# A change to a kernel

A Trainium2 kernel in raw Bass. Each change is traced through the code before it is run; then its result is given, and at the end why.

## The inputs

From the reference program:

~~~python
D_MODEL = 1024
BATCH = 1
SEQ = 1024
DEPTH = 1
DEC_BATCH = 8
DEC_SEQ = 4
PAST_LEN = 2048
PAGE_SIZE = 128
HEAD_DIM = 64
MIX_WIDTH = D_MODEL
DIFF_HEADS = MIX_WIDTH // (4 * HEAD_DIM)
DIFF_WIDTH = DIFF_HEADS * 2 * HEAD_DIM
DIL_WIDTH = MIX_WIDTH - DIFF_WIDTH
DIL_HEADS = DIL_WIDTH // HEAD_DIM
DIL_CONFIGS = ((128, 1), (512, 4), (2048, 16))
MAX_WINDOW = max(w for w, _ in DIL_CONFIGS)
PROJ_WIDTH = 3 * DIFF_WIDTH + 3 * DIL_WIDTH
ROPE_THETA = 10000.0
ATTN_SCALE = HEAD_DIM ** -0.5
Q_BLOCK = 128
N_KEYS = 128
N_EXPERTS = N_KEYS * N_KEYS
PEER_HEADS = 8
PEER_QDIM = 256
PEER_TOPK = 16
PEER_BLOCK = 128
NORM_EPS = 1e-6
SUBLN_EPS = 1e-5
NEG_INF = -1e30
kernel_name = "hymba_diffattn_dilated_peer_adaln_step"
_drawn_inputs = setup_inputs
def setup_inputs(seed: int = 0) -> dict:
    key = jax.random.key(seed)
    ks = jax.random.split(key, 24)
    f32 = jnp.float32
    n_pages = PAST_LEN // PAGE_SIZE
    n_used = DEC_BATCH * n_pages
    n_pool = n_used + max(1, n_used // 4)
    win_buf = min(MAX_WINDOW, PAST_LEN)
    def nrm(k, shape, s=1.0):
        return jax.random.normal(k, shape, f32) * s
    page_table = jax.random.permutation(ks[6], n_pool)[:n_used].reshape(DEC_BATCH, n_pages).astype(jnp.int32)
    return {
        "x_prompt": nrm(ks[0], (BATCH, SEQ, D_MODEL)),
        "x_sample": nrm(ks[1], (DEC_BATCH, DEC_SEQ, D_MODEL)),
        "cache_k_diff": nrm(ks[2], (DEPTH, n_pool, PAGE_SIZE, DIFF_HEADS, 2 * HEAD_DIM)),
        "cache_v_diff": nrm(ks[3], (DEPTH, n_pool, PAGE_SIZE, DIFF_HEADS, 2 * HEAD_DIM)),
        "state_k_win": nrm(ks[4], (DEPTH, DEC_BATCH, win_buf, DIL_HEADS, HEAD_DIM)),
        "state_v_win": nrm(ks[5], (DEPTH, DEC_BATCH, win_buf, DIL_HEADS, HEAD_DIM)),
        "page_table": page_table,
        "c_prompt": nrm(ks[7], (BATCH, D_MODEL)),
        "c_sample": nrm(ks[8], (DEC_BATCH, D_MODEL)),
        "ada_w": nrm(ks[9], (DEPTH, D_MODEL, 6 * D_MODEL), D_MODEL ** -0.5),
        "ada_b": nrm(ks[10], (DEPTH, 6 * D_MODEL), 0.01),
        "norm_attn_g": 1.0 + nrm(ks[11], (DEPTH, D_MODEL), 0.01),
        "norm_ffn_g": 1.0 + nrm(ks[12], (DEPTH, D_MODEL), 0.01),
        "w_in": nrm(ks[13], (DEPTH, D_MODEL, PROJ_WIDTH), D_MODEL ** -0.5),
        "w_o": nrm(ks[14], (DEPTH, MIX_WIDTH, D_MODEL), MIX_WIDTH ** -0.5),
        "diff_lambda": nrm(ks[15], (DEPTH, 4, HEAD_DIM), 0.1),
        "diff_subln_g": 1.0 + nrm(ks[16], (DEPTH, 2 * HEAD_DIM), 0.01),
        "peer_wq": nrm(ks[17], (DEPTH, D_MODEL, PEER_HEADS * PEER_QDIM), D_MODEL ** -0.5),
        "peer_keys": nrm(ks[18], (DEPTH, PEER_HEADS, 2, N_KEYS, PEER_QDIM // 2), (PEER_QDIM // 2) ** -0.5),
        "peer_u": nrm(ks[19], (DEPTH, N_EXPERTS, D_MODEL), D_MODEL ** -0.5),
        "peer_v": nrm(ks[20], (DEPTH, N_EXPERTS, D_MODEL), PEER_HEADS ** -0.5),
        "final_norm_g": 1.0 + nrm(ks[21], (D_MODEL,), 0.01),
    }
def setup_inputs(seed=0):
    import zlib
    import numpy as np
    out = dict(_drawn_inputs(seed))
    spreads = {}
    factors = {'ada_b': 3.217,
     'norm_attn_g': 6.442,
     'norm_ffn_g': 23.991,
     'diff_subln_g': 38.915,
     'final_norm_g': 29.862}
    for name, (base, spread) in spreads.items():
        noise = np.random.default_rng([zlib.crc32(name.encode()), seed]).standard_normal(out[name].shape)
        drawn = base * np.exp(spread * noise) if base else spread * noise
        out[name] = __import__('jax').numpy.asarray(drawn.astype(out[name].dtype))
    for name, factor in factors.items():
        out[name] = (out[name] * factor).astype(out[name].dtype)
    return out
~~~

## The kernel

This version passes the check below. Parts that the changes do not touch are left out, as marked.

~~~python
import math
from contextlib import ExitStack
import concourse.bass as bass
import numpy as np
from concourse import mybir
ACT = mybir.ActivationFunctionType
ALU = mybir.AluOpType
AX = mybir.AxisListType
F32 = mybir.dt.float32
F32R = mybir.dt.float32r
U32 = mybir.dt.uint32
I32 = mybir.dt.int32
ds = bass.ds
P = 128
D = 1024
KC = D // P
TP = 1024
NT = TP // P
NSEQ, SQ = 8, 4
TS = NSEQ * SQ
T = TP + TS
GROUP = 512
PROJ = 6 * GROUP
HD = 64
CH = GROUP // P
PAST = 2048
PAGES = PAST // P
NCOND = 1 + NSEQ
# ... lines 29 to 33 left out
NK = 128
PH = 8
TOPK = 16
NHC = 2 * PH
SHIFT1, SCALE1, GATE1, SHIFT2, SCALE2, GATE2 = range(6)
ND = 5
DT = ND * P
NBD, WD = 2, DT // 2
GTK = T - DT
GP = NT - ND
# ... lines 44 to 61 left out
def host_tables():
    half = HD // 2
# ... lines 64 to 75 left out
    row, part = np.arange(P) % SQ, np.arange(P) // TS
    keys = part[:, None] * (PAST // (P // TS)) + np.arange(PAST // (P // TS))[None, :]
    late = np.where(part[:, None] == P // TS - 1, PAST + np.arange(SQ)[None, :], 4 * PAST)
# ... lines 79 to 82 left out
    return {
# ... lines 84 to 88 left out
        "t_gsel": np.tile(np.eye(TS, dtype=np.float32), (P // TS, 1)),
# ... lines 90 to 93 left out
def project(nc, io, keep):
    ORDER = (5, 4, 2, 1, 0, 3)
    ROPE = (4, 1, 0, 3)
    UNITS = 6 * (NT + 1)
    BANKS = 4
    RAW = 3
    HALF = KC // 2
# ... lines 101 to 107 stand in the diff
        def sb(name, shape, dt=F32):
            return ctx.enter_context(nc.sbuf_tensor(name, shape, dt))
        xT = keep.OT
        hi = sb("p_hi", [P, KC, T], F32R)
        lo = sb("p_lo", [P, KC, T], F32R)
        whi = sb("p_whi", [P, 2, KC, GROUP], F32R)
        wlo = sb("p_wlo", [P, 2, KC, GROUP], F32R)
        raw = sb("p_raw", [P, RAW, HALF * GROUP])
        work = sb("p_work", [P, 2, T])
        rstd = sb("p_rstd", [P, T])
        cT = sb("p_cT", [P, KC, NCOND])
# ... lines 119 to 131 stand in the diff
        rope = room[:, (RING + 2) * GROUP:(RING + 2) * GROUP + (NT + 1) * 2 * HD].rearrange("p (i n) -> p i n", n=2 * HD)
        pj = ctx.enter_context(nc.psum_tensor("p_pj", [P, BANKS, GROUP], F32))
        pT = ctx.enter_context(nc.psum_tensor("p_pT", [P, 512], F32))
        pM = ctx.enter_context(nc.psum_tensor("p_pM", [P, GROUP], F32))
        pX = ctx.enter_context(nc.psum_tensor("p_pX", [P, CH, P], F32))
        small_in = nc.alloc_semaphore("p_small_in")
        rope_in = nc.alloc_semaphore("p_rope_in")
        x_in = [nc.alloc_semaphore(f"p_x_in{k}") for k in range(KC)]
        raw_in = [nc.alloc_semaphore(f"p_raw_in{u}") for u in range(RAW)]
# ... lines 141 to 156 left out
        whi_done = nc.alloc_semaphore("p_whi_done")
        wlo_done = nc.alloc_semaphore("p_wlo_done")
        h_done = nc.alloc_semaphore("p_h_done")
        hi_done = nc.alloc_semaphore("p_hi_done")
        lo_done = nc.alloc_semaphore("p_lo_done")
        late_done = nc.alloc_semaphore("p_late_done")
# ... lines 163 to 168 stand in the diff
        stored = [nc.alloc_semaphore(f"p_stored{u}") for u in range(RING)]
        tail = nc.alloc_semaphore("p_tail")
        dve = Steps(nc, "p_dve")
        ks = {1: "k_diff", 2: "v_diff", 4: "k_win", 5: "v_win"}
        loads = [("w", n) for n in range(2)]
        for phase in range(PHASES):
            loads += [("ada", KC * phase + k) for k in range(KC)] + [("w", 2 * phase + 2 + n) for n in range(2)]
        loads += [("w", n) for n in range(2 * PHASES + 2, 12)]
        place = {what: n for n, what in enumerate(loads)}
        def own_of(n):
            return slice(CUT * n, CUT * (n + 1))
        def group(n):
            return ORDER[n // (NT + 1)]
        def tile(n):
            return n % (NT + 1)
        def part(n):
# ... lines 185 to 190 stand in the diff
            return n + 1 - ropes(n)
        with nc.Block() as block:
            @block.sync
            def _(sp):
                def wait_slot(n):
                    if n >= RAW:
                        kind, m = loads[n - RAW]
                        if kind == "ada":
# ... lines 199 to 204 stand in the diff
                    g, half = ORDER[m // 2], m % 2
                    rows_of = io["w_in"][0, half * HALF * P:(half + 1) * HALF * P, g * GROUP:(g + 1) * GROUP]
                    sp.dma_start(raw[:, n % RAW].rearrange("p (k n) -> p k n", k=HALF),
                                 rows_of.rearrange("(k p) n -> p k n", p=P)).then_inc(raw_in[n % RAW], 16)
                def load_ada(m):
                    n = place["ada", m]
                    wait_slot(n)
                    phase, k = m // KC, m % KC
                    sp.dma_start(raw[:, n % RAW], io["ada_w"][0, k * P:(k + 1) * P, phase * BLOCKS * P:(phase + 1) * BLOCKS * P]
                                 ).then_inc(raw_in[n % RAW], 16)
# ... lines 215 to 233 left out
                sp.dma_start(names[0:NMOD, :], io["ada_b"][0].rearrange("(k p) -> k p", p=P)).then_inc(small_in, 16)
                for n, g in enumerate(("norm_attn_g", "norm_ffn_g")):
                    sp.dma_start(names[NMOD + n * KC:NMOD + (n + 1) * KC, :],
                                 io[g][0].rearrange("(k p) -> k p", p=P)).then_inc(small_in, 16)
                sp.dma_start(names[NMOD + 2 * KC:NMOD + 3 * KC, :],
                             io["final_norm_g"].rearrange("(k p) -> k p", p=P)).then_inc(small_in, 16)
                sp.dma_start(names[NMOD + 3 * KC:NMOD + 3 * KC + 1, :], io["diff_subln_g"]).then_inc(small_in, 16)
                sp.dma_start(lam, io["diff_lambda"]).then_inc(small_in, 16)
# ... lines 242 to 247 stand in the diff
                    load_w(m)
                for m in range(KC):
                    load_ada(m)
# ... lines 251 to 256 stand in the diff
                for n in range(UNITS):
# ... lines 258 to 264 stand in the diff
                    for gi in range(3, 6):
                        if n in range((NT + 1) * (gi - 1) + 2, (NT + 1) * (gi - 1) + 4):
                            load_w(2 * gi + n - (NT + 1) * (gi - 1) - 2)
                    store(n)
                    if n == 2 * (NT + 1) + RING:
                        for m, name in ((NT, "v_win_sample"), (2 * NT + 1, "k_win_sample")):
                            sp.wait_ge(stored[m % RING], 16 * transfers(m))
# ... lines 272 to 279 left out
            def _(act):
                def split_w(m):
                    n = place["w", m]
                    act.wait_ge(raw_in[n % RAW], 16 * (n // RAW) + 16)
                    gi, half = m // 2, m % 2
                    if gi >= 2:
                        act.wait_ge(proj_done, (NT + 1) * (gi - 1))
                    nc.scalar.activation(whi[:, gi % 2, half * HALF:(half + 1) * HALF],
                                         raw[:, n % RAW].rearrange("p (k n) -> p k n", k=HALF), ACT.Copy).then_inc(whi_done, 1)
                def row(phase):
# ... lines 290 to 293 left out
                    nc.scalar.activation(mrow[:], pM[:], ACT.Copy).then_inc(row_out, 1)
                act.wait_ge(small_in, 16 * NSMALL)
# ... lines 296 to 298 left out
                act.wait_ge(turned, 1)
                for k in range(KC):
                    act.wait_ge(x_in[k], 16)
# ... lines 302 to 313 stand in the diff
                        nc.scalar.activation(hi[:, k, own], work[:, k % 2, own], ACT.Identity,
# ... lines 315 to 323 stand in the diff
                            act.wait_ge(stored[n % RING], 16 * transfers(n - RING))
                        nc.scalar.activation(rows[part(n), n % RING], pj[part(n), n % BANKS], ACT.Copy).then_inc(v_rows, 1)
                    for phase in range(1, PHASES):
                        if n == ADA_AT[phase] + KC:
                            row(phase)
# ... lines 329 to 332 left out
            def _(pe):
                def chunk(m):
# ... lines 335 to 339 left out
                    for j in range(4):
                        mm = nc.tensor.matmul(pM[32 * j:32 * j + NCOND, :], cT[:, k, :],
                                              raw[:, n % RAW, j * GROUP:(j + 1) * GROUP], start=(k == 0),
                                              stop=(k == KC - 1), skip_group_check=True)
                    mm.then_inc(ada_used, 1)
                def turn_row(phase):
                    pe.wait_ge(row_out, phase + 1)
                    if phase:
                        pe.wait_ge(mod_out, phase)
# ... lines 349 to 354 stand in the diff
                        pe.wait_ge(wlo_done, 2 * gi + 2)
                    if n >= BANKS:
                        if group(n - BANKS) in ROPE:
                            pe.wait_ge(rope_read, ropes(n - BANKS))
                        else:
# ... lines 360 to 365 stand in the diff
                            pe.wait_ge(lo_done, KC * (i // 4) + k + 1)
                        if gi == 0 and i == NT and k == 0:
                            pe.wait_ge(late_lo, 1)
                        mm = split_product(nc, pj[:, n % BANKS], hi[:, k, cols], lo[:, k, cols], whi[:, gi % 2, k],
                                           wlo[:, gi % 2, k], k == 0, k == KC - 1)
                    mm.then_inc(proj_done, 1)
# ... lines 372 to 381 left out
                for k in range(KC):
                    pe.wait_ge(squared, k + 1)
                    for b in range(NBK):
                        mm = nc.tensor.matmul(pj[:, b, 0:W], keep.ones[:], work[:, k % 2, b * W:(b + 1) * W],
                                              start=(k == 0), stop=(k == KC - 1), skip_group_check=True)
                    mm.then_inc(summed, 1)
                for m in range(KC):
                    chunk(m)
# ... lines 390 to 395 stand in the diff
                        if n == ADA_AT[phase] + KC:
                            turn_row(phase)
            @block.vector
            def _(v):
                def params(phase):
                    v.wait_ge(row_turned, phase + 1)
# ... lines 402 to 470 left out
                nc.vector.tensor_copy(cT[:], pT[:, 0:KC * NCOND].rearrange("p (k s) -> p k s", k=KC)).then_inc(turned_out, 1)
                nc.vector.tensor_copy(keep.param[:], pT[:, 128:128 + NMOD + 3 * KC + 1]).then_inc(turned_out, 1)
                v.wait_ge(lam_all, 1)
                step(v, dve, nc.vector.tensor_copy(keep.neglam[:], pT[:, 256:257]))
# ... lines 475 to 480 stand in the diff
                v.wait_ge(root_done, 1)
                step(v, dve, nc.vector.reciprocal(rstd[:], rstd[:]))
# ... lines 483 to 500 left out
            def _(pool):
                def low_w(m):
                    n = place["w", m]
                    pool.wait_ge(whi_done, m + 1)
                    gi, half = m // 2, m % 2
# ... lines 506 to 513 stand in the diff
WIN_SHARE = (PAST - SQ) // WIN_SHARES
assert WIN_SHARES * WIN_SHARE == PAST - SQ
def copy_window(eng, io, t, j):
# ... lines 517 to 525 left out
def prompt_attn(nc, io, keep):
    NB = NT
# ... lines 528 to 530 left out
    BANKS = 2
    with ExitStack() as ctx:
        def sb(name, shape, dt=F32):
            return ctx.enter_context(nc.sbuf_tensor(name, shape, dt))
# ... lines 535 to 538 left out
        S = sb("a_S", [P, LEAD, 2, TP])
        A = sb("a_A", [P, 2, 2, TP])
        AT = sb("a_AT", [P, 2, 2, NB, P])
# ... lines 542 to 545 left out
        pS = ctx.enter_context(nc.psum_tensor("a_pS", [P, 2, TP], F32))
        pT = ctx.enter_context(nc.psum_tensor("a_pT", [P, BANKS, 4, P], F32))
        pO = ctx.enter_context(nc.psum_tensor("a_pO", [P, 2, 512], F32))
# ... lines 549 to 558 left out
        mixed = nc.alloc_semaphore("a_mixed")
# ... lines 560 to 577 left out
        with nc.Block() as block:
# ... lines 579 to 595 left out
            def _(pe):
# ... lines 597 to 607 left out
                def scores(t):
# ... lines 609 to 614 left out
                    for c0 in range(0, w, 512):
                        c1 = min(w, c0 + 512)
                        for s in range(2):
                            rows = slice(HD * s, HD * s + HD)
                            mm = nc.tensor.matmul(pS[:, s, c0:c1], qkT[rows, j % 2, 0, i * P:(i + 1) * P],
# ... lines 620 to 631 left out
                def mix(t):
# ... lines 633 to 638 left out
                    for k in range(i + 1):
                        if units(j) == 1:
                            mm = nc.tensor.matmul(pO[:, t % 2, 0:P], vv[:, j % 2, k], AT[:, t % 2, 0, k], start=(k == 0),
                                                  stop=(k == i))
                        else:
                            for s in range(2):
                                rows = slice(HD * s, HD * s + HD)
                                mm = nc.tensor.matmul(pO[rows, t % 2, 0:P], vv[:, j % 2, k, rows], AT[:, t % 2, s, k],
# ... lines 647 to 749 left out
W = T // NBK
# ... lines 751 to 753 left out
def sample_attn(nc, io, keep):
    R = 2 * CH * SQ
# ... lines 756 to 761 left out
        def sb(name, shape, dt=F32):
            return ctx.enter_context(nc.sbuf_tensor(name, shape, dt))
        bias = sb("s_bias", [P, 2, SW])
        gsel = sb("s_gsel", [P, R])
# ... lines 766 to 770 left out
        S = sb("s_S", [P, SW])
# ... lines 772 to 788 left out
        pT = pR[:, 2].rearrange("p (q n) -> p q n", q=PB)
# ... lines 790 to 792 left out
        small_in = nc.alloc_semaphore("s_small_in")
# ... lines 794 to 984 left out
    BANKS = 4
# ... lines 986 to 989 left out
        def sb(name, shape, dt=F32):
            return ctx.enter_context(nc.sbuf_tensor(name, shape, dt))
        whi = sb("o_whi", [P, KC, KC, P], F32R)
        wlo = sb("o_wlo", [P, KC, KC, P], F32R)
        raw = sb("o_raw", [P, 2, KC, P])
        sq = sb("o_sq", [P, 2, WIDE])
        part = sb("o_part", [P, 2, WIDE])
        hg = sb("o_hg", [P, 2, OWN])
        rstd = sb("o_rstd", [P, WIDE])
        late = sb("o_late", [P, KC, TS])
# ... lines 1000 to 1004 left out
        pj = ctx.enter_context(nc.psum_tensor("o_pj", [P, BANKS, 512], F32))
# ... lines 1006 to 1017 left out
        whi_done = nc.alloc_semaphore("o_whi_done")
        wlo_done = nc.alloc_semaphore("o_wlo_done")
# ... lines 1020 to 1088 left out
                def split_w(n):
                    act.wait_ge(wo_in[n % 2], 16 * (n // 2) + 16)
                    nc.scalar.activation(whi[:, n], raw[:, n % 2], ACT.Copy).then_inc(whi_done, 1)
# ... lines 1092 to 1156 left out
                def low_w(n):
                    pool.wait_ge(whi_done, n + 1)
                    nc.gpsimd.tensor_tensor(wlo[:, n], raw[:, n % 2], whi[:, n], ALU.subtract).then_inc(wlo_done, 1)
# ... lines 1160 to 1314 left out
def peer_route(nc, io, keep):
    HALF = P // 2
    GT = 4
    SLOTS = 4
# ... lines 1319 to 1321 left out
    NGT = P // GT
    GROUPS = NGT // 2
    ORDER = list(range(ND)) + [NT] + list(range(ND, NT))
# ... lines 1325 to 1332 left out
    WIDE = (GTK, DT)
# ... lines 1334 to 1336 left out
    with ExitStack() as ctx:
        def sb(name, shape, dt=F32):
            return ctx.enter_context(nc.sbuf_tensor(name, shape, dt))
# ... lines 1340 to 1348 left out
        place = sb("r_place", [P, PH, TOPK], U32)
        part = sb("r_part", [P, 4, PH * TOPK], U32)
# ... lines 1351 to 1366 left out
        S = spare[:, at0 + 2 * DT:at0 + 4 * DT].rearrange("p (u i n) -> p u i n", u=2, i=ND)
# ... lines 1368 to 1374 left out
        pS = ctx.enter_context(nc.psum_tensor("q_pS", [P, 3, 4, NK], F32))
        pq = pG[:].rearrange("p s t n -> p s (t n)").rearrange("p (u b) n -> p u b n", u=2)
        EARLY = NQ
# ... lines 1378 to 1380 left out
        uu = nc.alloc_sbuf_tensor_at("r_u", [P, 2, KC, P], F32, offset=keep.g_at)[:]
        kept_turned = nc.alloc_sbuf_tensor_at("r_kept", [P, ND - 2, 3 * P], F32, offset=keep.g_at + 4 * 2 * D)[:]
        pout = nc.alloc_sbuf_tensor_at("r_pout", [P, 2, DT], F32, offset=keep.g_at + 4 * KC * GTK)[:]
        uh, ul = wh, wl
        pa = pS[:, 0:2].rearrange("p u t n -> p u (t n)")
        wq_in = [nc.alloc_semaphore(f"q_wq_in{u}") for u in range(2)]
        u_in = [nc.alloc_semaphore(f"r_u_in{u}") for u in range(2)]
        uh_done = nc.alloc_semaphore("r_uh_done")
        ul_done = nc.alloc_semaphore("r_ul_done")
# ... lines 1390 to 1431 left out
        def half_at(n):
            return next(g for g in range(ND * NGT) if made_by(g) >= PER_HALF * (n + 1))
        with nc.Block() as block:
            @block.sync
            def _(sp):
# ... lines 1437 to 1461 left out
                def load_u(e):
                    if e >= 2:
                        sp.wait_ge(ul_done, e - 1)
                    sp.dma_start(uu[:, e % 2], io["peer_ut"][CQ * e]).then_inc(u_in[e % 2], 16)
                def store_p(e):
                    sp.wait_ge(p_out, NBD * e + NBD)
                    sp.dma_start(io["s_p"][e], pout[:, e % 2]).then_inc(p_stored[e % 2], 16)
                load(0)
                sp.wait_ge(queried, 2 * NHC)
                for e in range(2):
                    load_u(e)
                for done in range(ND * NGT):
                    for n in range(1, LATE):
# ... lines 1475 to 1488 stand in the diff
            def _(v):
                def rows(i, g):
                    pickT = pickTs[:, i % 2]
                    v.wait_ge(pick_out, i + 1)
                    if NGT * i + g >= SLOTS:
                        v.wait_ge(spread, NGT * i + g - SLOTS + 1)
# ... lines 1495 to 1710 left out
                def split_u(e):
                    act.wait_ge(u_in[e % 2], 16 * (e // 2) + 16)
                    if e >= 2:
                        act.wait_ge(dotted, NBD * (e - 2) + NBD)
                    nc.scalar.activation(uh[:, e % 2], uu[:, e % 2], ACT.Copy).then_inc(uh_done, 1)
# ... lines 1716 to 1760 left out
            def _(pool):
# ... lines 1762 to 1769 left out
                def low_u(e):
                    pool.wait_ge(uh_done, e + 1)
                    nc.gpsimd.tensor_tensor(ul[:, e % 2], uu[:, e % 2], uh[:, e % 2], ALU.subtract).then_inc(ul_done, 1)
                for i in range(ND):
                    pickT = pickTs[:, i % 2]
                    pool.wait_ge(pick_out, i + 1)
                    for q in range(NGT // SLOTS):
                        g0 = SLOTS * q
                        done = NGT * i + g0
# ... lines 1779 to 1801 left out
            def _(pe):
                def queries(x):
# ... lines 1804 to 1807 left out
                    if x >= NHC:
                        for k in range(KC):
                            mm = split_product(nc, pq[:, u, 0, 0:GTK], wh[:, u, k], wl[:, u, k], keep.hi_g[:, k],
                                               keep.lo_g[:, k], k == 0, k == KC - 1)
                    else:
                        for b in range(NBD):
                            cols = slice(b * WD, (b + 1) * WD)
                            for k in range(KC):
                                mm = split_product(nc, pq[:, u, b, 0:WD], wh[:, u, k], wl[:, u, k], keep.hi_d[:, k, cols],
                                                   keep.lo_d[:, k, cols], k == 0, k == KC - 1)
                    mm.then_inc(queried, 1)
                def scores(x):
# ... lines 1820 to 1825 left out
                    for i in range(ND if x < NHC else GP + 1):
                        w = P if x < NHC or i < GP else TS
                        mm = nc.tensor.matmul(pS[0:w, u if i < 4 else 2, i % 4], qT[:, u, i * P:i * P + w], keysT[:, c],
# ... lines 1829 to 1866 left out
                for i in range(ND):
                    for g in range(NGT):
                        u, done = g % SLOTS, NGT * i + g
# ... lines 1870 to 1884 left out
                        if i == 0 and g == 2 * SLOTS:
                            pe.wait_ge(pick_out, 1)
                            turn(ND - 1)
CQ = 4
NQ = NK // CQ
# ... lines 1890 to 1902 stand in the diff
        act_out = sb("e_act", [P, 2, WD])
        dots = sb("e_dots", [P, RING])
        gel = sb("e_gel", [P, RING])
        wts = sb("e_wts", [P, RING])
        vh = sb("e_vh", [P, CQ, D], F32R)
        vl = sb("e_vl", [P, CQ, D], F32R)
        ph = sb("e_ph", [P, CQ, DT], F32R)
        pl = sb("e_pl", [P, CQ, DT], F32R)
        uv = sb("e_uv", [P, RING, 2 * D])
        G = keep.rest[:, 0:4 * DT].rearrange("p (u h n) -> p u h n", u=2, h=2 * ND)
# ... lines 1913 to 1925 stand in the diff
        early_in = nc.alloc_semaphore("e_early_in")
        h_in = nc.alloc_semaphore("e_h_in")
        uh_done = nc.alloc_semaphore("e_uh_done")
        ul_done = nc.alloc_semaphore("e_ul_done")
# ... lines 1930 to 1938 left out
        h_ready = nc.alloc_semaphore("e_h_ready")
# ... lines 1940 to 1942 left out
        row_added = nc.alloc_semaphore("e_row_added")
        grow_done = nc.alloc_semaphore("e_grow_done")
        grow_out = nc.alloc_semaphore("e_grow_out")
        held = nc.alloc_semaphore("e_held")
        uview = io["peer_ut"]
        vview = io["peer_uv"].rearrange("(c e) d -> c e d", e=NK)[:, :, D:2 * D]
# ... lines 1949 to 1955 stand in the diff
        def dots_of(j):
            return None if j and j % 2 == 0 else (j + 1) // 2 if j + 1 < 2 * STEPS else None
# ... lines 1958 to 1962 left out
        def tile_of(s):
            return min(s // P, GP)
        def first_of(s):
            return s % P == 0 and s // P <= GP
        def last_of(s):
            return s == STEPS - 1 or (s % P == P - 1 and s // P < GP)
        with nc.Block() as block:
            @block.sync
# ... lines 1971 to 1985 stand in the diff
                    sp.dma_start(G[:, q], gview[ds(2 * i + c // 2, 1)].rearrange("a p n t -> (a p) n t")).then_inc(g_in[q], 16)
                def load_v(i, c):
                    sp.wait_ge(vl_done, CQ * i + c - 1)
                    sp.dma_start(vv[:, c % 2], row(vview, CQ * i + c)).then_inc(v_in[c % 2], 16)
# ... lines 1990 to 2012 stand in the diff
            def _(pe):
                pe.sem_inc(p_done, 2)
                pe.sem_inc(added, SUMS)
                def dot(i, half, c):
                    u = (UQ * half + c - 1) % 2
                    pe.wait_ge(uh_done, UQ * i + c)
# ... lines 2019 to 2054 left out
                with pe.Fori(0, NQ // 2) as j:
                    for half in range(2):
                        for c in range(1, CQ):
                            dot(2 * j + half, half, c)
                        out(2 * j + half)
# ... lines 2060 to 2069 stand in the diff
                        act.wait_ge(summed, OUTS * (c // CQ))
                    nc.scalar.activation(vh[:, c % CQ], vv[:, c % 2], ACT.Copy).then_inc(vh_done, 1)
                def gelus(i, m):
                    n = DOTS * i + m
                    c, b = m // NBD, m % NBD
# ... lines 2075 to 2084 left out
                    if i:
                        act.wait_ge(summed, OUTS * i)
                    nc.scalar.activation(ph[:, c, b * WD:(b + 1) * WD], act_out[:, m % 2], ACT.Copy).then_inc(ph_done, 1)
                def h_load(t):
                    act.dma_start(hrow, io["s_h"][t]).then_inc(h_in, 16)
# ... lines 2090 to 2098 stand in the diff
                    nc.scalar.activation(gel[:, r], dots[:, r], ACT.Gelu).then_inc(row_gelu, 1)
                    act.wait_ge(row_gelu, s + 1)
                    nc.scalar.activation(wts[:, r], gel[:, r], ACT.Copy, scale=keep.g_w[:, s:s + 1]).then_inc(row_weighed, 1)
                def gathers(i, slot):
                    for j in share(slot):
                        s = dots_of(NR * i + j)
                        if s is not None:
# ... lines 2106 to 2122 stand in the diff
                    act.wait_ge(keep.g_stored[n], 16 * ND)
                h_load(0)
                h_copy(0)
                for i in range(NQ):
                    for m in range(DOTS):
                        gelus(i, m)
                        if m in V_AT:
# ... lines 2130 to 2137 stand in the diff
            def _(v):
                def row_dot(s):
                    r = s % RING
                    v.wait_ge(uv_in[r], 16 * (s // RING) + 16)
                    if first_of(s):
                        v.wait_ge(h_ready, tile_of(s) + 1)
# ... lines 2144 to 2190 left out
                for i in range(NQ):
                    for m in range(DOTS):
                        weigh(i, m)
                    for n in range(OUTS):
                        add(i, n)
                        gathers(i, share(DOTS + n))
            @block.gpsimd
# ... lines 2198 to 2204 stand in the diff
                def low_p(i, m):
                    n, c, b = DOTS * i + m, m // NBD, m % NBD
                    cols = slice(b * WD, (b + 1) * WD)
                    pool.wait_ge(ph_done, n + 1)
                    nc.gpsimd.tensor_tensor(pl[:, c, cols], act_out[:, m % 2], ph[:, c, cols], ALU.subtract).then_inc(pl_done, 1)
# ... lines 2210 to 2228 left out
                for i in range(NQ):
                    for m in range(DOTS):
                        if m == 3:
                            low_u(UQ * i + 2)
                        if m in V_AT:
                            low_v(CQ * i + V_AT.index(m))
# ... lines 2235 to 2242 stand in the diff
        def sb(name, shape, dt=F32):
            return ctx.enter_context(nc.sbuf_tensor(name, shape, dt))
        xT = sb("f_xT", [P, KC, T])
# ... lines 2246 to 2250 left out
        gsel = sb("f_gsel", [P, TS])
# ... lines 2252 to 2372 left out
    before = nc.snapshot_sems()
# ... lines 2374 to 2376 left out
def build(nc, io):
    keep = Keep()
    with ExitStack() as ctx:
        def sb(name, shape, dt=F32):
            return ctx.enter_context(nc.sbuf_tensor(name, shape, dt))
# ... lines 2382 to 2410 left out
        with ExitStack() as few:
            keep.g_at = nc.sbuf_base
            keep.hi_g = few.enter_context(nc.sbuf_tensor("k_hi_g", [P, KC, GTK], F32R))
# ... lines 2414 to 2446 left out
    io = {name: nc.dram_tensor(name, a.shape, mybir.dt.from_np(a.dtype), kind="ExternalInput").ap()
          for name, a in arrays.items()}
    for name, shape in OUTPUTS.items():
        io[name] = nc.dram_tensor(name, shape, F32, kind="ExternalOutput").ap()
    for name, shape in SCRATCH.items():
        io[name] = nc.dram_tensor(name, shape, F32).ap()
# ... lines 2453 to 2455 left out
~~~

## The check

Each version is built for the chip and then run in the instruction-level simulator with its race detector on. The run must end, and the outputs must be finite and agree with the reference within bounds. A version can fail by a data race, a semaphore race, a deadlock, NaN or inf, wrong values, a read of memory that it has not written, or a refusal by the build. The simulator fills memory that was never written with NaN and refuses most reads of bytes that still belong to an earlier tile.

## Change 1, to the kernel above

~~~diff
--- before.py
+++ after.py
@@ -101,7 +101,8 @@
     PHASES = 3
     BLOCKS = NMOD // PHASES
     CUT = 4 * P
-    NSMALL = 11
+    NSMALL = 12
+    SIDE = 2
     ADA_AT = {1: 2, 2: 13}
     RING = 8
     with ExitStack() as ctx:
@@ -119,13 +120,14 @@
         gs1 = sb("p_gs1", [P, KC, NCOND])
         names = sb("p_names", [P, P])
         mrow = sb("p_mrow", [P, GROUP])
-        late = mrow[:, 0:KC * TS].rearrange("p (k t) -> p k t", k=KC)
         lsum = sb("p_lsum", [1, 2])
         lexp = sb("p_lexp", [1, 2])
         ldiff = sb("p_ldiff", [1, 1])
         crow, csilu = (work[0:NCOND, u, 0:D] for u in range(2))
         lam = mrow[0:1, 0:4 * HD].rearrange("p (n e) -> p n e", n=4)
         lprod = mrow[0:1, 4 * HD:5 * HD]
+        gsel = sb("p_gsel", [P, TS])
+        late = sb("p_late", [P, KC, TS])[:]
         room = xT[:].rearrange("p k t -> p (k t)")
         rows = room[:, 0:RING * GROUP].rearrange("p (b n) -> p b n", b=RING)
         tA, tB = (room[:, (RING + u) * GROUP:(RING + u + 1) * GROUP] for u in range(2))
@@ -163,6 +165,8 @@
         late_hi = nc.alloc_semaphore("p_late_hi")
         late_lo = nc.alloc_semaphore("p_late_lo")
         proj_done = nc.alloc_semaphore("p_proj_done")
+        side_read = nc.alloc_semaphore("p_side_read")
+        side_out = nc.alloc_semaphore("p_side_out")
         rope_read = nc.alloc_semaphore("p_rope_read")
         rope_rows = nc.alloc_semaphore("p_rope_rows")
         v_rows = nc.alloc_semaphore("p_v_rows")
@@ -185,6 +189,9 @@
             return slice(0, P) if tile(n) < NT else slice(P - TS, P)
         def transfers(n):
             return sum(1 + (group(m) in ks and (tile(m) < NT or group(m) < 3)) for m in range(n % RING, n + 1, RING))
+        def side_half(n):
+            m = n - (NT + 1) * (SIDE - 1) - 3
+            return 2 * (m // (NT + 1)) + m % (NT + 1) if m >= 0 and m % (NT + 1) < 2 and m // (NT + 1) < 6 - SIDE else None
         def ropes(n):
             return sum(group(m) in ROPE for m in range(n + 1))
         def plains(n):
@@ -199,6 +206,8 @@
                             sp.wait_ge(ada_used, m + 1)
                         else:
                             sp.wait_ge(wlo_done, m + 1)
+                            if m >= 2 * SIDE:
+                                sp.wait_ge(side_read, m - 2 * SIDE + 1)
                 def load_w(m):
                     n = place["w", m]
                     wait_slot(n)
@@ -242,6 +251,7 @@
                 sp.dma_start(keep.ident[:], io["t_ident"]).then_inc(small_in, 16)
                 sp.dma_start(keep.iota[:], io["t_iota"]).then_inc(small_in, 16)
                 sp.dma_start(keep.halves[:], io["t_halves"]).then_inc(small_in, 16)
+                sp.dma_start(gsel[:], io["t_gsel"]).then_inc(small_in, 16)
                 for k in range(KC):
                     sp.dma_start(xT[:, k], io["x_t"][:, k]).then_inc(x_in[k], 16)
                 for m in range(2):
@@ -251,6 +261,7 @@
                 for m in range(2, 4):
                     load_w(m)
                 load_ada(KC)
+                load_ada(KC + 1)
                 sp.wait_ge(late_lo, 1)
                 sp.dma_start(rope[:, 0:NT], io["t_rope"][0:TP].rearrange("(i p) n -> p i n", p=P)).then_inc(rope_in, 16)
                 sp.dma_start(rope[P - TS:P, NT], io["t_rope"][TP:T]).then_inc(rope_in, 16)
@@ -258,7 +269,7 @@
                     for phase in range(1, PHASES):
                         if n == ADA_AT[phase] - 2 and phase > 1:
                             load_ada(KC * phase)
-                        if n in range(ADA_AT[phase] - 1, ADA_AT[phase] + KC - 2):
+                        if n in range(ADA_AT[phase] - (phase > 1), ADA_AT[phase] + KC - 2):
                             load_ada(KC * phase + 2 + n - ADA_AT[phase])
                     if n in range(ADA_AT[1] + KC - 2, ADA_AT[1] + KC):
                         load_w(4 + n - ADA_AT[1] - KC + 2)
@@ -302,12 +313,15 @@
                     if k >= 2:
                         act.wait_ge(summed, k - 1)
                     nc.scalar.activation(work[:, k % 2], xT[:, k], ACT.Square).then_inc(squared, 1)
-                    if k in (5, 7):
-                        split_w(k // 6)
+                    if k in (4, 5):
+                        split_w(k - 4)
                 act.wait_ge(mean_done, 1)
                 nc.scalar.activation(rstd[:], rstd[:], ACT.Sqrt).then_inc(root_done, 1)
                 row(0)
+                split_w(2)
                 for n in range(2):
+                    if n:
+                        split_w(3)
                     own = own_of(n)
                     for k in range(KC):
                         act.wait_ge(h_done, KC * n + k + 1)
@@ -315,9 +329,11 @@
                                              bias=keep.mod[:, SHIFT1 * KC + k, 0:1]).then_inc(hi_done, 1)
                 act.wait_ge(late_done, 1)
                 nc.scalar.activation(hi[:, :, TP:T], late, ACT.Copy).then_inc(late_hi, 1)
-                for m in range(2, 4):
-                    split_w(m)
                 for n in range(UNITS):
+                    if n and side_half(n - 1) is not None and side_half(n - 1) % 2:
+                        g = side_half(n - 1) // 2
+                        act.wait_ge(side_read, 2 * g + 2)
+                        nc.scalar.activation(work[:, g % 2, 0:GROUP], pT[:], ACT.Copy).then_inc(side_out, 1)
                     if group(n) not in ROPE:
                         act.wait_ge(proj_done, n + 1)
                         if n >= RING:
@@ -349,6 +365,16 @@
                     for c in range(CH):
                         tr = nc.tensor.transpose(pX[:, c], mrow[:, c * P:(c + 1) * P], keep.ident[:])
                     tr.then_inc(row_turned, 1)
+                def side(m):
+                    n = place["w", 2 * SIDE + m]
+                    pe.wait_ge(raw_in[n % RAW], 16 * (n // RAW) + 16)
+                    if m % 2 == 0 and m:
+                        pe.wait_ge(side_out, m // 2)
+                    for j in range(4):
+                        mm = nc.tensor.matmul(pT[TS * j:TS * (j + 1), :], late[:, HALF * (m % 2) + j],
+                                              raw[:, n % RAW, j * GROUP:(j + 1) * GROUP], start=(m % 2 == 0),
+                                              stop=(m % 2 == 1), skip_group_check=True)
+                    mm.then_inc(side_read, 1)
                 def unit(n):
                     gi, i = n // (NT + 1), tile(n)
                     if i == 0:
@@ -360,6 +386,12 @@
                             pe.wait_ge(v_rows, plains(n - BANKS))
                     elif n == 0:
                         pe.wait_ge(mean_done, 1)
+                    if i == NT and gi >= SIDE:
+                        g = gi - SIDE
+                        pe.wait_ge(side_out, g + 1)
+                        nc.tensor.matmul(pj[part(n), n % BANKS], gsel[:], work[:, g % 2, 0:GROUP], start=True, stop=True
+                                         ).then_inc(proj_done, 1)
+                        return
                     cols = slice(i * P, (i + 1) * P) if i < NT else slice(T - P, T)
                     for k in range(KC):
                         if gi == 0 and i in (0, 4):
@@ -390,6 +422,8 @@
                 turn_row(0)
                 for n in range(UNITS):
                     unit(n)
+                    if side_half(n) is not None:
+                        side(side_half(n))
                     for phase in range(1, PHASES):
                         if n in range(ADA_AT[phase], ADA_AT[phase] + KC):
                             chunk(KC * phase + n - ADA_AT[phase])
@@ -475,6 +509,11 @@
                 nc.vector.memset(keep.sign[:, 1:2], 1.0)
                 step(v, dve, nc.vector.tensor_tensor(keep.sign[:, 0:1], keep.halves[:, 1:2], keep.neglam[:], ALU.mult))
                 nc.vector.tensor_tensor(keep.sign[:, 0:1], keep.sign[:, 0:1], keep.halves[:, 0:1], ALU.add)
+                for m in range(2):
+                    v.wait_ge(whi_done, m + 1)
+                    nc.vector.tensor_tensor(wlo[:, 0, m * HALF:(m + 1) * HALF],
+                                            raw[:, place["w", m]].rearrange("p (k n) -> p k n", k=HALF),
+                                            whi[:, 0, m * HALF:(m + 1) * HALF], ALU.subtract).then_inc(wlo_done, 1)
                 v.wait_ge(summed, KC)
                 nc.vector.tensor_scalar(rstd[:].rearrange("p (b w) -> p b w", b=NBK), pj[:, 0:NBK, 0:W], 1.0 / D, EPS,
                                         ALU.mult, ALU.add).then_inc(mean_done, 1)
@@ -506,8 +545,7 @@
                     ks_of = slice(half * HALF, (half + 1) * HALF)
                     nc.gpsimd.tensor_tensor(wlo[:, gi % 2, ks_of], raw[:, n % RAW].rearrange("p (k n) -> p k n", k=HALF),
                                             whi[:, gi % 2, ks_of], ALU.subtract).then_inc(wlo_done, 1)
-                for m in range(2):
-                    low_w(m)
+                pool.wait_ge(wlo_done, 2)
                 for m in range(2, 12):
                     low_w(m)
 WIN_SHARES = 28
@@ -1475,14 +1513,15 @@
                         if done == rows_before(SPOTS * (n - 1)) + OPENS:
                             load(n)
                     for e in range(EARLY):
-                        if done == half_at(NBD * e + 1):
-                            if e + 2 < EARLY:
-                                load_u(e + 2)
-                            if e:
-                                store_p(e - 1)
+                        if e >= 2 and done == (half_at(NBD * (e - 4) + 1) + SLOTS + 1 if e >= 4 else 2 * SLOTS + e):
+                            load_u(e)
+                        if done == half_at(NBD * e + 1) + 2:
+                            store_p(e)
                     if done % GROUPS == GROUPS - 1:
                         store(done // NGT, done % NGT // GROUPS)
-                store_p(EARLY - 1)
+                for e in range(EARLY):
+                    if half_at(NBD * e + 1) + 2 >= ND * NGT:
+                        store_p(e)
                 for u in range(2):
                     sp.wait_ge(p_stored[u], 16 * (EARLY // 2))
             @block.vector
@@ -1890,13 +1929,13 @@
 DOTS = CQ * NBD
 UQ = CQ - 1
 OUTS = NBD * KC
-RING = 4
+RING = 5
 SUMS = 2
 def peer_experts(nc, io, keep):
     with ExitStack() as ctx:
         def sb(name, shape, dt=F32):
             return ctx.enter_context(nc.sbuf_tensor(name, shape, dt))
-        uu = sb("e_u", [P, 2, KC, P])
+        uu = sb("e_u", [P, KC, P])
         vv = sb("e_v", [P, 2, D])
         uh = sb("e_uh", [P, 2, KC, P], F32R)
         ul = sb("e_ul", [P, 2, KC, P], F32R)
@@ -1913,13 +1952,13 @@
         Gt = G.rearrange("p u h (c t) -> p u h c t", c=2)
         early = keep.rest[:, 4 * DT:5 * DT]
         hrow = sb("e_hrow", [P, D])[:]
-        grow = sb("e_grow", [P, D])[:]
+        grow = hrow
         acc = keep.acc
         pa = ctx.enter_context(nc.psum_tensor("e_pa", [P, 2, 512], F32))
         po = ctx.enter_context(nc.psum_tensor("e_po", [P, SUMS, 512], F32))
         pY = ctx.enter_context(nc.psum_tensor("e_pY", [P, D], F32))
         h = ctx.enter_context(nc.psum_tensor("e_h", [P, D], F32))
-        u_in = [nc.alloc_semaphore(f"e_u_in{u}") for u in range(2)]
+        u_in = nc.alloc_semaphore("e_u_in")
         v_in = [nc.alloc_semaphore(f"e_v_in{u}") for u in range(2)]
         g_in = [nc.alloc_semaphore(f"e_g_in{u}") for u in range(2)]
         uv_in = [nc.alloc_semaphore(f"e_uv_in{u}") for u in range(RING)]
@@ -1949,7 +1988,7 @@
         V_AT = (1, 2, 4, 5)
         NR = 2 * STEPS // NQ
         assert NR * NQ == 2 * STEPS
-        BESIDE = (2, 2, 2, 1, 2, 1, 1, 0) + (0,) + (1,) * (OUTS - 1)
+        BESIDE = (1, 2, 2, 2, 2, 2, 1, 0) + 2 * ((0,) + (1,) * (OUTS // 2 - 1))
         assert len(BESIDE) == DOTS + OUTS and sum(BESIDE) == NR
         def share(slot):
             return range(sum(BESIDE[:slot]), sum(BESIDE[:slot + 1]))
@@ -1971,15 +2010,17 @@
             def _(sp):
                 for u in range(2):
                     sp.dma_start(vv[:, u], vview[u]).then_inc(v_in[u], 16)
+                for c in range(1, UQ):
+                    sp.wait_ge(ul_done, c)
+                    sp.dma_start(uu[:], uview[1 + c]).then_inc(u_in, 16)
                 for n in range(2):
                     sp.wait_ge(keep.g_stored[n], 16 * ND)
                 for u in range(2):
                     sp.dma_start(G[:, u], gview[u]).then_inc(g_in[u], 16)
-                def load_u(i, half, c):
-                    sp.wait_ge(ul_done, UQ * i + c - 1)
-                    u = (UQ * half + c) % 2
-                    sp.dma_start(uu[:, u], uview[ds(CQ * i + CQ * (c // UQ) + 1 + c % UQ, 1)].rearrange("a p k e -> (a p) k e")
-                                 ).then_inc(u_in[u], 16)
+                def load_u(i, c):
+                    sp.wait_ge(ul_done, UQ * i + c)
+                    sp.dma_start(uu[:], uview[ds(CQ * i + CQ * (c // UQ) + 1 + c % UQ, 1)].rearrange("a p k e -> (a p) k e")
+                                 ).then_inc(u_in, 16)
                 def load_g(i, c):
                     sp.wait_ge(p_done, NBD * (CQ * i + c - 2) + 2)
                     q = c % CQ // 2
@@ -1990,23 +2031,20 @@
                 def load_early(i):
                     sp.wait_ge(p_done, DOTS * i + NBD + 2)
                     sp.dma_start(early, io["s_p"][ds(i + 1, 1)].rearrange("a p t -> (a p) t")).then_inc(early_in, 16)
-                def quad(i, half):
-                    load_u(i, half, UQ)
+                def quad(i):
+                    load_early(i)
                     load_v(i, 2)
-                    load_early(i)
                     load_v(i, 3)
-                    load_u(i, half, UQ + 1)
                     load_g(i, 4)
+                    load_u(i, UQ)
                     load_v(i, 4)
                     load_v(i, 5)
                     load_g(i, 6)
-                    load_u(i, half, UQ + 2)
+                    load_u(i, UQ + 1)
+                    load_u(i, UQ + 2)
                 sp.dma_start(early, io["s_p"][0]).then_inc(early_in, 16)
-                load_u(0, 0, 2)
-                with sp.Fori(0, NQ // 2 - 1) as j:
-                    for half in range(2):
-                        quad(2 * j + half, half)
-                quad(NQ - 2, 0)
+                with sp.Fori(0, NQ - 1) as i:
+                    quad(i)
                 for c in (2, 3):
                     load_v(NQ - 1, c)
             @block.tensor
@@ -2060,10 +2098,10 @@
             @block.scalar
             def _(act):
                 def split_u(c):
-                    act.wait_ge(u_in[c % 2], 16 * (c // 2) + 16)
+                    act.wait_ge(u_in, 16 * c + 16)
                     if c >= 2:
                         act.wait_ge(dotted, NBD * (c - 2) + NBD)
-                    nc.scalar.activation(uh[:, c % 2], uu[:, c % 2], ACT.Copy).then_inc(uh_done, 1)
+                    nc.scalar.activation(uh[:, c % 2], uu[:], ACT.Copy).then_inc(uh_done, 1)
                 def split_v(c):
                     act.wait_ge(v_in[c % 2], 16 * (c // 2) + 16)
                     if c >= CQ:
@@ -2090,9 +2128,9 @@
                 def h_copy(t):
                     act.wait_ge(h_in, 16 * t + 16)
                     nc.scalar.activation(h[:], hrow, ACT.Copy).then_inc(h_ready, 1)
-                    if t < GP:
-                        act.wait_ge(h_ready, t + 1)
-                        h_load(t + 1)
+                    if t == 0:
+                        act.wait_ge(h_ready, 1)
+                        h_load(1)
                 def weigh(s):
                     r = slice(s % RING, s % RING + 1)
                     act.wait_ge(row_dotted, s + 1)
@@ -2106,17 +2144,19 @@
                             weigh(s)
                             if last_of(s) and s < STEPS - 1:
                                 h_copy(tile_of(s) + 1)
+                            if s % P == 8 and 0 < tile_of(s) < GP:
+                                act.wait_ge(grow_out, 16 * tile_of(s))
+                                h_load(tile_of(s) + 1)
                         s = sums_of(NR * i + j)
                         if s is not None and last_of(s):
                             t = tile_of(s)
                             act.wait_ge(row_added, s + 1)
-                            if t:
-                                act.wait_ge(grow_out, 16 * t)
+                            if t < GP:
+                                act.wait_ge(h_ready, t + 2)
                             nc.scalar.activation(grow, pY[:], ACT.Copy).then_inc(grow_done, 1)
                             act.wait_ge(grow_done, t + 1)
                             act.dma_start(io["s_go"][t], grow).then_inc(grow_out, 16)
-                act.dma_start(uu[:, 0], uview[1]).then_inc(u_in[0], 16)
-                act.dma_start(uu[:, 1], uview[2]).then_inc(u_in[1], 16)
+                act.dma_start(uu[:], uview[1]).then_inc(u_in, 16)
                 split_u(0)
                 split_u(1)
                 for n in range(2):
@@ -2130,8 +2170,8 @@
                             split_v(CQ * i + V_AT.index(m))
                         gathers(i, m)
                     for n in range(OUTS):
-                        if n in (0, 2) and i + 1 < NQ:
-                            split_u(UQ * (i + 1) + n // 2)
+                        if n in (0, 6) and i + 1 < NQ:
+                            split_u(UQ * (i + 1) + n // 6)
                         gathers(i, DOTS + n)
                 act.wait_ge(grow_out, 16 * (GP + 1))
             @block.vector
@@ -2198,7 +2238,7 @@
             def _(pool):
                 def low_u(c):
                     pool.wait_ge(uh_done, c + 1)
-                    nc.gpsimd.tensor_tensor(ul[:, c % 2], uu[:, c % 2], uh[:, c % 2], ALU.subtract).then_inc(ul_done, 1)
+                    nc.gpsimd.tensor_tensor(ul[:, c % 2], uu[:], uh[:, c % 2], ALU.subtract).then_inc(ul_done, 1)
                 def low_v(c):
                     pool.wait_ge(vh_done, c + 1)
                     nc.gpsimd.tensor_tensor(vl[:, c % CQ], vv[:, c % 2], vh[:, c % CQ], ALU.subtract).then_inc(vl_done, 1)
@@ -2235,8 +2275,8 @@
                         low_p(i, m)
                         gathers(i, m)
                     for n in range(OUTS):
-                        if n in (0, 2) and i + 1 < NQ:
-                            low_u(UQ * (i + 1) + n // 2)
+                        if n in (0, 6) and i + 1 < NQ:
+                            low_u(UQ * (i + 1) + n // 6)
                         gathers(i, DOTS + n)
 def finish(nc, io, keep):
     with ExitStack() as ctx:
~~~

### Trace

1. Hunks in order.
   - `project` constants and buffers: NSMALL 12, SIDE 2, new `p_gsel` and `p_late` (late leaves `mrow`), semaphores `side_read` and `side_out`, `side_half`.
   - SP: `wait_slot` gains a `side_read` wait, a `gsel` load is added, and `load_ada(KC + 1)` moves up.
   - ACT: `split_w` calls move, and a side copy goes from `pT` to `work`. PE: `side(m)` fills `pT`, and a `gsel` matmul fills `pj`.
   - DVE makes the first two `wlo` halves; Pool starts at m=2.
   - `peer_route` SP: new trip points for `load_u` and `store_p`.
   - `peer_experts`: RING 5, one `uu` buffer and one `u_in`, `grow = hrow`, new BESIDE, `quad` reordered, h loads and grow waits changed, second `split_u`/`low_u` at n=6.

2. Side product indices. `m = n - 12`, so units 12,13 give halves 0,1; 21,22 give 2,3; 30,31 give 4,5; 39,40 give 6,7. Half m uses `place["w", 4 + m]`. Strip j adds k=j (start) and k=4+j (stop) at partitions 32j to 32j+31 of `pT`, each its own quadrant. The Trainium skill's PSUM page says `first_mm` clears the bank only in the quadrants written, so the strips do not clear each other. `t_gsel` is four stacked 32x32 identities, so the `gsel` matmul sums the strips into `pj[96:128]`, which is `part(n)`. The values agree.

3. Who writes the new operands first? `gsel` is a twelfth `small_in` transfer: nine are printed in the old code, and the other two fall in left-out lines. ACT waits `16 * NSMALL` before it reaches `side_out`, on which PE waits. `late` is copied to `hi` after `late_done`; unit 8 waits `late_lo`, and side(0) follows unit 12. Ordered.

4. `pT` and `work` reuse. side(2) waits `side_out` 1, side(4) waits 2, side(6) waits 3. ACT's copy for g=2 overwrites `work` slot 0 after `side_read` 6, which PE raises after unit 26 read that slot; the TensorE page has matmuls completing in program order. At the first copy (ACT n=14), PE has passed `lo_done` 16 and the sums. Does `pT` still hold names unread? DVE reads them before `mean_done`, which unit 0 waits on. Closed.

5. `raw` slots. Order: w0,w1 at 0,1; ada0-7 at 2-9; w2,w3 at 10,11; ada8-15 at 12-19; w4,w5 at 20,21; ada16-23 at 22-29; w6 on from 30. `load_ada(9)` at 13 waits `wlo_done` 3, reached through ACT's `split_w(2)` after `row(0)` and Pool's `low_w(2)`. Loop loads run 10 at n=2 to 15 at n=7; phase 2 loads 16 at n=11 and 17 to 23 at n=12 to 18. ada17 (slot of w4) waits `side_read` 1, raised after unit 12; chunk 17 comes at n=14. w6 is loaded at SP n=20 for side(2) at n=21. No cycle shows; the left-out `split_w(4)` site is unchanged.

6. `wlo_done` now has two incrementing engines. Pool's `pool.wait_ge(wlo_done, 2)` puts its increments after DVE's two. DVE reads `raw` slots 0 and 1, and ada1 and ada2 wait `wlo_done` 1 and 2. DVE needs `whi_done` 2, given by ACT at k=4 and 5 with no ada dependence. Closed.

7. Space in `project`, named buffers in bytes: hi and lo 67584, whi and wlo 65536, raw 24576, work 8448, rstd 4224, OT 33792 (taken as KC x T), cT and gs1 576, names 512, mrow 2048: 207296. New: 1024+128, giving 208448 of about 212,800. The remaining keep tensors are left out, so the total cannot be formed; the growth is 1152. In `peer_experts`, +8192 for `uv` balances -4096 for `uu` and -4096 for `grow`.

8. `peer_route`. e=2 loads at done=10, e=3 at 11, e>=4 at `half_at(2(e-4)+1)+5`; the wait `ul_done` e-1 still protects the slot. Stores whose point is 160 or later run after the loop, so none is missed. `made_by` and ACT's split points are left out; no fault is visible.

9. Single `uu`. Unit c's load waits `ul_done` c (SP c=1,2; then `UQ * i + c`), and `low_u` follows `uh_done`. Only one load is in flight, so `u_in` 16c+16 has one meaning. Index for c=3,4,5 is 4(i+1)+1..3, correct. Fori 0 to 30 loads units up to 95.

10. Does `quad` deadlock? `load_early` waits weigh count 8i+2, needing V halves 4i and 4i+1 already loaded. `load_v(i,2)` then precedes its use at m=4. `load_u(i,UQ)` waits `ul_done` 3i+3 (Pool m=3); the next waits 3i+4 (Pool n=0) and serves n=6; the last waits 3i+5 (n=6) and serves the next trip. No cycle. BESIDE sums 12+14=26 and STEPS=416.

11. `grow = hrow`, with GP=3 and `hrow` in turn. Tile 0: `h_load(1)` after `h_ready` 1. At s=127 `h_copy(1)` reads it; then `act.wait_ge(h_ready, t + 2)` and the t=0 result is written into `hrow` and sent by `act.dma_start(io["s_go"][t], grow)`. At s=136, `act.wait_ge(grow_out, 16 * tile_of(s))` waits 16 before `h_load(2)`. The t=1 write follows `h_copy(2)`, so it is safe. At s=264 the wait is 32, before `h_load(3)`; the t=2 write follows `h_copy(3)`, also safe.

12. What orders the last write, t=3 at s=415, after the t=2 store's read of `hrow`? That store completes at `grow_out` 48. The guard `if s % P == 8 and 0 < tile_of(s) < GP` is false at s=392, because tile_of is 3. The write's own guard `if t < GP` is false too, and the old `if t: act.wait_ge(grow_out, 16 * t)` was removed. ACT waits only `row_added` 416, which comes from the row work and not from this store. The next `grow_out` wait is the final `16 * (GP + 1)`, after the write.

13. Can sharing ACT's queue order them? The DMA page places the transfer on the SDMA engines and gives the completion semaphore as the ordering; issue order on ACT does not hold the later activation. `grow_done` concerns the copy before the store, not its end. The 32 steps between make a real overlap unlikely in time, but supply no ordering. A left-out DVE or Pool wait on `grow_out` could not be ruled out by text, though the printed ACT path holds every wait that replaced the old one.

14. Forecast: everything in `project`, `peer_route` and the single `uu` closes on the printed lines. The remaining fault is certain in structure: the t=3 `activation(grow, pY[:])` overwrites `hrow` with nothing waiting for the t=2 store to finish reading it. A race detector should report an SBUF write against an unordered DMA read. The values would most likely be right in simulated time, so the race is the first failure.

Verdict before the run: it fails with a data race (chance of passing: 14 in 100).

### Result

The version failed with a data race.

~~~text
RaceCondition: Single-core race (core 0)
WRITE(e_hrow) without proper synchronization with prior op READ(e_hrow) that updates e_grow_out to 48, but this WRITE only waited on e_grow_out >= 32 since its last clear or decrement (185 increments before that are not counted). The prior op is SDMA packets on HWDGE queue of Activation (qActDynamicHW) engines 0,1,2,3,4,5,6,7,8,9,10,11,12,13,14,15 (#39 on engine 0).
Prior Instruction I-24919 : ACT DMACopy wait:S[e_grow_done]>=3 out=[dt.float32@s_go_set+262144:[[1024, 128], [1, 1024]]] in=[dt.float32@e_hrow_set:[[1024, 128], [1, 1024]]] queue=qActDynamicHW mode=Copy oob_is_err=True cce_op=AluOpType.bypass single_packet=False ant_dge_precooked=True  update:S[e_grow_out]+=16
Current Instruction I-25164 : ACT Activation wait:S[e_row_added]>=416 out=[dt.float32@e_hrow_set:[[1024, 128], [1, 1024]]] in=[dt.float32@e_pY_set:[[1024, 128], [1, 1024]], 0, 1, 0] func=ActivationFunctionType.Copy  update:S[e_grow_done]++1
~~~

## Trying a fix

Step 12 found this fault: the WRITE of `e_hrow` behind `e_row_added` 416 is the t=3 copy, the READ raising `e_grow_out` to 48 is the t=2 store, and the 32 is the wait at s=264. The t=3 copy must wait for 48.

~~~diff
--- before.py
+++ after.py
@@ -2154,4 +2154,6 @@
                             if t < GP:
                                 act.wait_ge(h_ready, t + 2)
+                            else:
+                                act.wait_ge(grow_out, 16 * t)
                             nc.scalar.activation(grow, pY[:], ACT.Copy).then_inc(grow_done, 1)
                             act.wait_ge(grow_done, t + 1)
~~~

At t=3 ACT now waits for `grow_out` 48, the full completion of the t=2 store, before it overwrites `hrow`. That store was issued earlier on ACT and depends on nothing that follows, so no deadlock arises. Earlier tiles remain ordered through `h_load` and `h_ready`. The buffers are unchanged. The remaining risk is a wrong value or a fault in the last steps or `finish`, which the first run did not reach. Chance of passing: 88 in 100.

The patched version passed the check.

The run confirms that the patched version ends without a race, with its outputs inside the bounds; it was not run on a chip. The patch cures the fault: at t=3 alone it makes ACT wait for the earlier store's full completion. It keeps the rest of the change. No other printed write of `hrow` lacks such an order.

## Why change 1 failed

The deciding rule is in the Trainium skill's DMA page: issuing a DMA from ACT does not hold a later activation there until the DMA has ended, and its completion semaphore at the full count shows that it has. Before the change `if t: act.wait_ge(grow_out, 16 * t)` protected every copy after the first. A chip could be harmed in principle, by late rows sent in place of tile 2's, though the steps between make overlap unlikely; not run.

The trace in hindsight. Steps 11 to 13 decided it, and the message names the same pair.

One hedge, not an error: step 13 says "the printed ACT path holds every wait that replaced the old one" after conceding that a DVE or Pool wait "could not be ruled out by text"; the message settles that doubt.

Step 8 rested on left-out `made_by` and split points, step 5 on the unprinted `split_w(4)` site, and step 7 on unprinted keep tensors. The patched version differs by this wait alone and passed, so those doubts close for the simulator.

Step 10's reason for `load_early` is not borne out by the printed lines: ACT runs `gelus(i, 1)` before `split_v` of V row 4i at m=1, and row 4i+1 is split only at m=2, so weigh count 8i+2 is not shown to need either row. Its finding of no cycle stands, and the patched run ended.

To carry over. When two buffers are merged and a wait is moved from the write to an intervening load, check each write that no such load precedes, here the last tile's, for an order behind the previous store's read, such as a wait on that store's full semaphore count.
